# A change to a kernel

A Trainium2 kernel in Tile. Each change is traced through the code before it is run; then its result is given, and at the end why.

## The inputs

From the reference program:

~~~python
D_MODEL = 1024
BATCH = 1
SEQ = 2048
DEPTH = 1
GLA_WIDTH = D_MODEL // 2
DIFF_WIDTH = D_MODEL - GLA_WIDTH
GLA_HEADS = 4
GLA_DV = GLA_WIDTH // GLA_HEADS
GLA_DK = GLA_DV // 2
GLA_QK = GLA_HEADS * GLA_DK
GLA_GATE_RANK = 16
GLA_GATE_NORM = 16.0
GLA_CHUNK = 64
DIFF_HEADS = 4
DIFF_DV = DIFF_WIDTH // DIFF_HEADS
DIFF_DQK = DIFF_DV // 2
DIFF_QK = DIFF_HEADS * 2 * DIFF_DQK
Q_BLOCK = 128
ROPE_THETA = 10000.0
D_FF = 4 * D_MODEL
EPS = 1e-6
N_ADA = 6
PROJ_SIZES = (GLA_QK, GLA_QK, GLA_WIDTH, GLA_GATE_RANK, GLA_WIDTH, DIFF_QK, DIFF_QK, DIFF_WIDTH)
PROJ_WIDTH = sum(PROJ_SIZES)
kernel_name = "hybrid_gla_diffattn_parallel_block"
_drawn_inputs = setup_inputs
def setup_inputs(seed: int = 0) -> dict:
    key = jax.random.key(seed)
    ks = jax.random.split(key, 24)
    f32 = jnp.float32
    def nrm(k, shape, scale):
        return jax.random.normal(k, shape, f32) * scale
    def gain(k, shape):
        return 1.0 + 0.02 * jax.random.normal(k, shape, f32)
    offsets = jax.random.randint(ks[2], (BATCH, 1), 0, 1024, dtype=jnp.int32)
    positions = offsets + jnp.arange(SEQ, dtype=jnp.int32)[None, :]
    return {
        "x": nrm(ks[0], (BATCH, SEQ, D_MODEL), 1.0),
        "c": nrm(ks[1], (BATCH, D_MODEL), 1.0),
        "positions": positions,
        "ada_w": nrm(ks[3], (DEPTH, D_MODEL, N_ADA * D_MODEL), D_MODEL ** -0.5),
        "ada_b": nrm(ks[4], (DEPTH, N_ADA * D_MODEL), 0.02),
        "pre_norm_mix": gain(ks[5], (DEPTH, D_MODEL)),
        "post_norm_mix": gain(ks[6], (DEPTH, D_MODEL)),
        "w_in": nrm(ks[7], (DEPTH, D_MODEL, PROJ_WIDTH), D_MODEL ** -0.5),
        "gla_gate_w": nrm(ks[8], (DEPTH, GLA_GATE_RANK, GLA_QK), GLA_GATE_RANK ** -0.5),
        "gla_gate_b": nrm(ks[9], (DEPTH, GLA_QK), 0.1),
        "gla_norm": gain(ks[10], (DEPTH, GLA_DV)),
        "lambda_q1": nrm(ks[11], (DEPTH, DIFF_DQK), 0.1),
        "lambda_k1": nrm(ks[12], (DEPTH, DIFF_DQK), 0.1),
        "lambda_q2": nrm(ks[13], (DEPTH, DIFF_DQK), 0.1),
        "lambda_k2": nrm(ks[14], (DEPTH, DIFF_DQK), 0.1),
        "diff_norm": gain(ks[15], (DEPTH, DIFF_DV)),
        "w_out": nrm(ks[16], (DEPTH, D_MODEL, D_MODEL), D_MODEL ** -0.5),
        "pre_norm_mlp": gain(ks[17], (DEPTH, D_MODEL)),
        "post_norm_mlp": gain(ks[18], (DEPTH, D_MODEL)),
        "w_up": nrm(ks[19], (DEPTH, D_MODEL, D_FF), D_MODEL ** -0.5),
        "w_down": nrm(ks[20], (DEPTH, D_FF, D_MODEL), D_FF ** -0.5),
    }
def setup_inputs(seed=0):
    import zlib
    import numpy as np
    out = dict(_drawn_inputs(seed))
    spreads = {}
    factors = {'pre_norm_mix': 3.6,
     'post_norm_mix': 4.775,
     'gla_norm': 6.727,
     'lambda_k1': 4.77,
     'lambda_q2': 5.39,
     'lambda_k2': 7.916,
     'diff_norm': 8.0,
     'pre_norm_mlp': 5.91,
     'post_norm_mlp': 6.343}
    for name, (base, spread) in spreads.items():
        noise = np.random.default_rng([zlib.crc32(name.encode()), seed]).standard_normal(out[name].shape)
        drawn = base * np.exp(spread * noise) if base else spread * noise
        out[name] = __import__('jax').numpy.asarray(drawn.astype(out[name].dtype))
    for name, factor in factors.items():
        out[name] = (out[name] * factor).astype(out[name].dtype)
    return out
~~~

## The kernel

This version passes the check below. Parts that the changes do not touch are left out, as marked.

~~~python
import math
from contextlib import ExitStack
import concourse.bass as bass
import concourse.tile as tile
from concourse import mybir
from concourse.masks import make_identity
from concourse._compat import with_exitstack
F32 = mybir.dt.float32
F32R = mybir.dt.float32r
BF16 = mybir.dt.bfloat16
I32 = mybir.dt.int32
AF = mybir.ActivationFunctionType
ALU = mybir.AluOpType
AX = mybir.AxisListType
PSUM = bass.MemoryType.PSUM
DRAM = bass.MemoryType.DRAM
P = 128
S = 2048
D = 1024
NK = D // P
NH = 4
DFF = 4096
EPS = 1e-6
NT = S // 512
NTOK = S // P
# ... lines 26 to 31 stand in the diff
TWO_PI_2 = 0.0019340515136718750
TWO_PI_3 = 2.0 * math.pi - TWO_PI_1 - TWO_PI_2
MAGIC = 12582912.0
PI_LO = 3.1415925
@with_exitstack
def tile_hybrid_block(
    ctx, tc, x, c, pos, inv_freq, ada_w, ada_b, ada_g, pre_mix, post_mix, w_in, w_lr,
    gate_w, gate_b, gla_norm, lams, diff_norm, w_out, pre_mlp, post_mlp, w_up, w_down, out,
):
    nc = tc.nc
    dram = ctx.enter_context(tc.tile_pool(name="dram", bufs=1, space=DRAM))
    const = ctx.enter_context(tc.tile_pool(name="const", bufs=1))
    kS = [dram.tile([4, P, S], F32, name=f"kS{h}") for h in range(2)]
# ... lines 45 to 47 left out
    gvS = [dram.tile([P, 4, 512], F32, name=f"gvS{t}") for t in range(NT)]
    sogS = [dram.tile([P, NH, 512], F32, name=f"sogS{t}") for t in range(NT)]
    mixS = [dram.tile([P, 4, 2 * NH, 2, P], F32, name=f"mixS{t}") for t in range(NT)]
    gtS = [dram.tile([1, D], F32, name=f"gtS{i}") for i in range(2)]
    xnS = [dram.tile([P, D], F32, name=f"xnS{i}") for i in range(NTOK)]
    x1S = [dram.tile([P, D], F32, name=f"x1S{i}") for i in range(NTOK)]
    ident = const.tile([P, P], F32, name="ident")
    make_identity(nc, ident)
    ones = const.tile([P, P], F32, name="ones")
# ... lines 57 to 59 left out
    nc.gpsimd.affine_select(out=tri, in_=tri, pattern=[[1, P]], compare_op=ALU.is_ge, fill=0.0,
                            base=0, channel_multiplier=-1)
# ... lines 62 to 67 left out
    cols = const.tile([P, 48], F32, name="cols")
# ... lines 69 to 71 left out
    prem = const.tile([P, 2, NK], F32, name="prem")
    nc.sync.dma_start(prem[:, 0, :], pre_mix)
    nc.sync.dma_start(prem[:, 1, :], pre_mlp)
    gnc = const.tile([P, 2], F32, name="gnc")
    nc.sync.dma_start(gnc[:, 0:1], gla_norm)
    nc.sync.dma_start(gnc[:, 1:2], diff_norm)
    gbc = const.tile([P, 2], F32, name="gbc")
    nc.sync.dma_start(gbc, gate_b)
    ivf = const.tile([P, 1], F32, name="ivf")
    nc.sync.dma_start(ivf, inv_freq)
    gw2 = const.tile([32, 2, P], F32, name="gw2")
    nc.sync.dma_start(gw2[0:16], gate_w)
    nc.sync.dma_start(gw2[16:32], gate_w)
    lamt = const.tile([P, 4, 64], F32, name="lamt")
# ... lines 86 to 91 stand in the diff
        nc.scalar.activation(y, y, AF.Exp, scale=-0.5)
        v = pool.tile([P, n], F32, tag=tag + "v", name=tag + "v", bufs=2)
        nc.vector.tensor_scalar(v, ss, inv_n, EPS, op0=ALU.mult, op1=ALU.add)
        w = pool.tile([P, n], F32, tag=tag + "w", name=tag + "w", bufs=2)
        nc.vector.tensor_tensor(w, y, y, op=ALU.mult)
        nc.vector.scalar_tensor_tensor(w, w, -0.5, v, op0=ALU.mult, op1=ALU.mult)
        r = pool.tile([P, n], F32, tag=tag + "r", name=tag + "r", bufs=2)
        nc.vector.scalar_tensor_tensor(r, w, 1.5, y, op0=ALU.add, op1=ALU.mult)
        return r
    def load_norm(src, xp, xtag, xb):
        xts = []
        ss = xp.tile([P, 4], F32, tag="nss", name="nss", bufs=2)
        for i in range(4):
            xt = xp.tile([P, D], F32, tag=xtag, name="nx", bufs=xb)
            nc.sync.dma_start(xt, src[i])
            junk = xp.tile([P, D], BF16, tag="njunk", name="njunk", bufs=1)
            nc.scalar.activation(junk, xt, AF.Square, accum_out=ss[:, i:i + 1])
            xts.append(xt)
        r = rsqrt_col(xp, ss, 4, 1.0 / D, "nr")
        for i in range(4):
            nc.vector.tensor_scalar(xts[i], xts[i], r[:, i:i + 1], None, op0=ALU.mult)
        return xts
    def modulate(xts, a1, sh, hi, lo, tp, ttag, tb, pp, ptag, pb):
        for k in range(NK):
            ps = pp.tile([P, 512], F32, tag=ptag, name="ntr", bufs=pb)
            for i in range(4):
                nc.tensor.transpose(ps[:, i * P:(i + 1) * P], xts[i][:, k * P:(k + 1) * P], ident)
            hf = tp.tile([P, 512], F32, tag=ttag, name="nhf", bufs=tb)
            nc.scalar.activation(hf, ps, AF.Identity, bias=sh[:, k:k + 1], scale=a1[:, k:k + 1])
            nc.vector.tensor_copy(hi[:, k, :], hf)
            eng = nc.gpsimd if k % 2 else nc.vector
            eng.tensor_tensor(lo[:, k, :], hf, hi[:, k, :].bitcast(F32), op=ALU.subtract)
    def attention(tlist, sb, pw, pb, pp, tags, kb_, vb_, lag):
        steps = [(t, h, j) for t in tlist for h in range(NH) for j in range(4)]
        heads, qts, tiles, outs, rsd = {}, {}, {}, {}, {}
        dmask = sb.tile([P, 512], F32, tag="dmask", name="dmask", bufs=1)
        nc.gpsimd.memset(dmask, 0.0)
        nc.gpsimd.affine_select(out=dmask[:, 384:512], in_=dmask[:, 384:512], pattern=[[-1, P]],
                                compare_op=ALU.is_ge, fill=NEG, base=0, channel_multiplier=1)
# ... lines 131 to 138 left out
                    kt = sb.tile([P, 2, 512], F32R, tag="K", name="K", bufs=kb_)
                    nc.sync.dma_start(kt.bitcast(F32), rot_rows(kS, h, ci * 512, 512))
                    vt = sb.tile([P, 4, P], F32, tag="V", name="V", bufs=vb_)
# ... lines 142 to 160 left out
                ps = pp.tile([P, 512], F32, tag=tags["S"][0], name="S", bufs=tags["S"][1])
# ... lines 162 to 193 left out
                outs[t, h] = pp.tile([P, 4, P], F32, tag=tags["O"][0], name="O", bufs=tags["O"][1])
            nb = 4 * t + j + 1
            kbs = range(4 * g, min(4 * g + 4, nb))
            tp = pp.tile([P, 4, P], F32, tag=tags["T"][0], name="PT", bufs=tags["T"][1])
# ... lines 198 to 204 left out
        def finish(t, h):
# ... lines 206 to 214 left out
            gps = pp.tile([P, 4, P], F32, tag=tags["T"][0], name="dps", bufs=tags["T"][1])
            for j in range(4):
                nc.tensor.transpose(gps[:, j, :], on[:, j, :], ident)
            mo = sb.tile([P, 4, 2, P], F32R, tag="dmo", name="dmo", bufs=1)
# ... lines 219 to 223 left out
        for s in range(n + lag):
            cur = steps[s] if s < n else None
            old = steps[s - lag] if s >= lag else None
            if cur is not None:
                for a in range(3):
                    load(steps[min(s + a, n - 1)])
                tiles[cur] = ([sb.tile([P, pw], F32, tag="P", name="P", bufs=pb) for _ in range(2)],
                              [sb.tile([P, 4], F32, tag="nm", name="nm", bufs=8) for _ in range(2)],
                              sb.tile([P, 2, 2], F32, tag="sums", name="sums", bufs=4))
            nq = cur[0] + 1 if cur is not None else 0
            np_ = old[0] + 1 if old is not None else 0
            for ci in range(max(nq, np_)):
                if ci < nq:
                    qk(cur, ci)
                if ci < np_:
                    pv(old, ci)
                yield
            if cur is not None:
                softmax(cur)
            if old is not None:
                del tiles[old]
                if old[2] == 3:
                    finish(old[0], old[1])
    c0 = ExitStack()
# ... lines 248 to 254 stand in the diff
        return sb.tile(list(shape), dt, tag="tA", name=name, bufs=8)
    nc.scalar.preload_act_table_set("natural_log_exp_and_others")
    ca = const.tile([P, NK], F32, name="ca")
    nc.scalar.activation(ca, ccol, AF.Exp, scale=-1.0)
    nc.vector.tensor_scalar(ca, ca, 1.0, None, op0=ALU.add)
    nc.vector.reciprocal(ca, ca)
    nc.vector.tensor_tensor(ca, ca, ccol, op=ALU.mult)
    def rope_tables():
        for t in range(NT):
            pi = tA("posi", I32)
            nc.sync.dma_start(pi, pos[:, t * 512:(t + 1) * 512].partition_broadcast(P))
            ang = tA("ang")
# ... lines 267 to 283 left out
    def ada_chunk(j):
        acc = sb.tile([P, D], F32, tag="adacc", name="adacc", bufs=1)
        for k in range(NK):
            raw = sb.tile([P, D], F32, tag="wraw", name="adaraw", bufs=3)
# ... lines 288 to 302 left out
        rowb = sb.tile([P, D], F32, tag="wraw", name="rowb", bufs=3)
        gt = sb.tile([P, D], F32, tag="wraw", name="gt", bufs=3)
# ... lines 305 to 310 left out
        rowb2 = sb.tile([P, D], F32, tag="wraw", name="rowb2", bufs=3)
# ... lines 312 to 323 left out
    def run(g, n=None):
        while n is None or n > 0:
            if next(g, run) is run:
                return False
            n = None if n is None else n - 1
        return True
    def run_hp(g, n=None):
        with tc.high_priority(offset=HP):
            return run(g, n)
    hT = {}
    def norm_in(t):
        hi = sb.tile([P, NK, 512], F32R, tag="hThi", name="hThi", bufs=2)
        lo = sb.tile([P, NK, 512], F32R, tag="hTlo", name="hTlo", bufs=2)
        xts = load_norm([x[t * 512 + i * P:t * 512 + (i + 1) * P, :] for i in range(4)], sg, "nx", 4)
        modulate(xts, prem[:, 0, :], cols[:, 0:NK], hi, lo, sb, "tA", 8, pp, "C", 2)
        hT[t] = (hi, lo)
    def ada_cols_pe(j):
        ps = [ps_proj("adarow") for _ in range(2)]
        for k in range(NK):
            raw = sb.tile([P, D], F32, tag="wraw", name="adaraw", bufs=3)
            nc.sync.dma_start(raw, ada_w[k * P:(k + 1) * P, j * D:(j + 1) * D])
            for b in range(2):
                nc.tensor.matmul(ps[b][0:1, :], ca[:, k:k + 1], raw[:, b * 512:(b + 1) * 512], start=(k == 0),
                                 stop=(k == NK - 1))
        row = sb.tile([1, D], F32, tag="adacc", name="row", bufs=1)
        nc.vector.tensor_copy(row[:, 0:512], ps[0][0:1, :])
        nc.scalar.copy(row[:, 512:D], ps[1][0:1, :])
        pc = pp.tile([P, 512], F32, tag="B", name="adapc", bufs=2)
        for b in range(NK):
            nc.tensor.matmul(pc[:, b:b + 1], row[:, b * P:(b + 1) * P], ones[0:1, 0:1], start=True, stop=True)
        nc.vector.tensor_tensor(cols[:, j * NK:(j + 1) * NK], cols[:, j * NK:(j + 1) * NK], pc[:, 0:NK], op=ALU.add)
    run(ada_cols(1))
    make_a1(0, 1)
# ... lines 357 to 378 stand in the diff
    lam_s = sb.tile([P, 2], F32, tag="lam_s", name="lam_s", bufs=1)
    nc.vector.tensor_reduce(lam_s, lam_p, axis=AX.X, op=ALU.add)
    nc.scalar.activation(lam_s, lam_s, AF.Exp)
    nc.vector.tensor_tensor(neglam, lam_s[:, 1:2], lam_s[:, 0:1], op=ALU.subtract)
    nc.vector.tensor_scalar(neglam, neglam, -LAM_INIT, None, op0=ALU.add)
    nc.vector.tensor_scalar(gnc[:, 1:2], gnc[:, 1:2], 1.0 - LAM_INIT, None, op0=ALU.mult)
# ... lines 385 to 396 stand in the diff
            wlo += [wl[:, k, :] for k in range(4)]
        return whi, wlo
    def proj_t(w, cb, t):
        ps = ps_proj("projt")
        whi, wlo = w
        hi, lo = hT[t]
        cs = slice(cb * P, (cb + 1) * P)
        for k in range(NK):
            nc.tensor.matmul(ps, whi[k][:, cs], hi[:, k, :], start=(k == 0), stop=False)
            nc.tensor.matmul(ps, whi[k][:, cs], lo[:, k, :], start=False, stop=False)
            nc.tensor.matmul(ps, wlo[k][:, cs], hi[:, k, :], start=False, stop=(k == NK - 1))
        return ps
    def proj_n(w, t, i2):
        ps = ps_proj("projn")
        whi, wlo = w
        hi, lo = hT[t]
        for i in range(2):
            o = ps[:, i * 256:(i + 1) * 256]
            tk = slice((2 * i2 + i) * P, (2 * i2 + i + 1) * P)
            for k in range(NK):
                nc.tensor.matmul(o, hi[:, k, tk], whi[k], start=(k == 0), stop=False)
# ... lines 418 to 449 stand in the diff
            w = load_w(2 + q)
            for t in ts2:
                for i2 in range(2):
                    ps = proj_n(w, t, i2)
                    ev = tA("gvev", F32, (P, 2, 256))
                    nc.scalar.copy(ev.rearrange("p a b -> p (a b)"), ps)
                    nc.gpsimd.dma_start(gvS[t][:, 2 * i2:2 * i2 + 2, 256 * q:256 * q + 256], ev)
        for q in range(2):
            w = load_w(4 + q)
            for j in range(2):
                for t in ts2:
                    ps = proj_t(w, j, t)
                    ev = tA("ogev")
                    nc.scalar.activation(ev, ps, AF.Exp, scale=-1.0)
                    nc.scalar.activation(ev, ev, AF.Ln, bias=one_c)
                    nc.scalar.activation(ev, ev, AF.Exp, scale=-1.0)
                    nc.vector.tensor_tensor(ev, ps, ev, op=ALU.mult)
                    nc.gpsimd.dma_start(sogS[t][:, 2 * q + j, :], ev)
        w = load_w(0)
        for j in range(2):
            for t in ts2:
                ps = proj_t(w, j, t)
                nc.vector.scalar_tensor_tensor(E[t, j], ps, 0.125, E[t, j], op0=ALU.mult, op1=ALU.mult)
        w = load_w(1)
        for j in range(2):
# ... lines 475 to 488 stand in the diff
            kdT = sg.tile([P, 256], F32, tag="kdT", name="kdT", bufs=2)
            nc.scalar.copy(kdT, tps)
            AT = sg.tile([P, 2, 2, P], F32, tag="AT", name="AT", bufs=2)
            for hh in range(2):
                sps = pp.tile([P, 2, P], F32, tag="B", name="sps", bufs=2)
                r = slice(64 * hh, 64 * hh + 64)
                for j in range(2):
                    nc.tensor.matmul(sps[:, j, :], Ei[t, j][r, cs], E[t, j][r, cs], start=True, stop=True)
# ... lines 497 to 535 stand in the diff
            cosT[t] = sb.tile([P, 512], F32, tag="cosT", name="cosT", bufs=2)
            sinT[t] = sb.tile([P, 512], F32, tag="sinT", name="sinT", bufs=2)
            nc.sync.dma_start(cosT[t], ropeS[t][0])
            nc.sync.dma_start(sinT[t], ropeS[t][1])
        for p in range(4):
            w = load_w(6 + p)
            dst = qS if p < 2 else kS
            scale = 0.125 if p < 2 else 1.0
            for t in ts2:
                fab = []
                for cb in range(2):
                    ps = proj_t(w, cb, t)
                    f = tA("rf")
# ... lines 549 to 561 left out
                for g, src in ((0, r1), (1, fb)):
                    hi = sb.tile([P, 512], F32R, tag="rhi", name="rhi", bufs=2)
                    lo = sb.tile([P, 512], F32R, tag="rlo", name="rlo", bufs=2)
                    nc.vector.tensor_copy(hi, src)
                    nc.vector.tensor_tensor(lo, src, hi.bitcast(F32), op=ALU.subtract)
                    tk = slice(t * 512, (t + 1) * 512)
# ... lines 568 to 570 left out
        for q in range(2):
            w = load_w(10 + q)
            for t in ts2:
                for i2 in range(2):
# ... lines 575 to 580 left out
                    yield
    gates(0)
    gates(1)
    gla_proj((0, 1))
    dp, ga = diff_proj((0, 1)), gla((0, 1))
    while run_hp(ga, 1) | run(dp, 1):
        pass
    norm_in(2)
    norm_in(3)
    gates(2)
    gates(3)
    gla_proj((2, 3))
    dp, ga = diff_proj((2, 3)), gla((2, 3))
# ... lines 594 to 614 stand in the diff
    for k in range(NK):
        raw = sw.tile([P, D], F32, tag="wx", name="woraw", bufs=3)
        nc.gpsimd.dma_start(raw, w_out[k * P:(k + 1) * P, :])
        wh = sw.tile([P, D], F32R, tag=f"wohi{k}", name="wohi", bufs=1)
        wl = sw.tile([P, D], F32R, tag=f"wolo{k}", name="wolo", bufs=1)
        nc.scalar.copy(wh, raw)
        nc.vector.tensor_tensor(wl, raw, wh.bitcast(F32), op=ALU.subtract)
        wohi.append(wh)
        wolo.append(wl)
    def out_proj(tiles):
        for tk in tiles:
            mx = sw.tile([P, 2 * NH, 2, P], F32R, tag="mx", name="mx", bufs=2)
            nc.sync.dma_start(mx.bitcast(F32), mixS[tk // 4][:, tk % 4])
            xt = sw.tile([P, D], F32, tag="wx", name="wxt", bufs=3)
            nc.sync.dma_start(xt, x[tk * P:(tk + 1) * P, :])
# ... lines 630 to 637 stand in the diff
                    nc.tensor.matmul(yp, mx[:, k, 0, :], wolo[k][:, cs], start=False, stop=False)
                    nc.tensor.matmul(yp, mx[:, k, 1, :], wohi[k][:, cs], start=False, stop=(k == NK - 1))
                    if k % 2:
                        yield
                with tc.high_priority(offset=HP1):
                    junk = sw.tile([P, 512], BF16, tag="wjunk", name="wjunk", bufs=1)
                    nc.scalar.activation(junk, yp, AF.Square, accum_out=ss[:, b:b + 1])
                yps.append(yp)
            with tc.high_priority(offset=HP1):
                s1 = sw.tile([P, 1], F32, tag="ws1", name="ws1", bufs=2)
                nc.vector.tensor_tensor(s1, ss[:, 0:1], ss[:, 1:2], op=ALU.add)
                r = rsqrt_col(sw, s1, 1, 1.0 / D, "wr")
                yt = sw.tile([P, D], F32, tag="wx", name="wyt", bufs=3)
                for b in range(2):
                    cs = slice(512 * b, 512 * b + 512)
                    nc.vector.scalar_tensor_tensor(yt[:, cs], yps[b], r, gtg[:, cs], op0=ALU.mult, op1=ALU.mult)
                nc.gpsimd.tensor_tensor(xt, xt, yt, op=ALU.add)
                nc.gpsimd.dma_start(x1S[tk], xt)
                s2 = sw.tile([P, 1], F32, tag="ws2", name="ws2", bufs=2)
                nc.scalar.activation(yt, xt, AF.Square, accum_out=s2)
                r2 = rsqrt_col(sw, s2, 1, 1.0 / D, "wq")
# ... lines 659 to 664 stand in the diff
            run(op, 1)
        i += 1
    run(op)
    cA.close()
    c2 = ExitStack()
    sh = c2.enter_context(tc.tile_pool(name="p2h", bufs=2, side="right", reuse_waits="tile"))
    FC = 2
    def norm_mid(half, pp, ptag, pb):
        out_ = []
        for t in range(2):
            hi = sh.tile([P, NK, 512], F32R, tag=f"h2hi{t}", name="h2hi", bufs=1)
            lo = sh.tile([P, NK, 512], F32R, tag=f"h2lo{t}", name="h2lo", bufs=1)
            tk0 = 8 * half + 4 * t
            xts = []
            for i in range(4):
                xt = sh.tile([P, D], F32, tag="mraw", name="nx", bufs=4)
                nc.sync.dma_start(xt, xnS[tk0 + i])
                xts.append(xt)
# ... lines 683 to 691 stand in the diff
    nc.sync.dma_start(gtg, gtS[1].partition_broadcast(P))
    def split(raw, hi, lo):
        nc.scalar.copy(hi, raw)
        nc.vector.tensor_tensor(lo, raw, hi.bitcast(F32), op=ALU.subtract)
    def up(ff):
        raw = sh.tile([P, NK, P], F32, tag="mraw", name="upraw", bufs=4)
        nc.sync.dma_start(raw, w_up[ff])
        whi = sh.tile([P, NK, P], F32R, tag="uphi", name="uphi", bufs=2)
        wlo = sh.tile([P, NK, P], F32R, tag="uplo", name="uplo", bufs=2)
        split(raw, whi, wlo)
        ut = []
        for t in range(2):
            ps = pp.tile([P, 512], F32, tag="up", name="up", bufs=2)
            hi, lo = h2[t]
            for k in range(NK):
                nc.tensor.matmul(ps, whi[:, k, :], hi[:, k, :], start=(k == 0), stop=False)
                nc.tensor.matmul(ps, whi[:, k, :], lo[:, k, :], start=False, stop=False)
                nc.tensor.matmul(ps, wlo[:, k, :], hi[:, k, :], start=False, stop=(k == NK - 1))
            r = sm.tile([P, 512], F32, tag="relu", name="relu", bufs=2)
            nc.scalar.activation(r, ps, AF.Relu)
            nc.vector.tensor_tensor(r, r, r, op=ALU.mult)
            uhi = sm.tile([P, 512], F32R, tag="uhi", name="uhi", bufs=6)
            ulo = sm.tile([P, 512], F32R, tag="ulo", name="ulo", bufs=6)
            split(r, uhi, ulo)
            ut.append((uhi, ulo))
        return ut
    def down_w(ff):
        raw = sh.tile([P, D], F32, tag="mraw", name="dnraw", bufs=4)
        nc.sync.dma_start(raw, w_down[ff * P:(ff + 1) * P, :])
        dhi = sm.tile([P, D], F32R, tag="dnhi", name="dnhi", bufs=4)
# ... lines 722 to 727 stand in the diff
            us, wds = [], []
            for f in range(FC):
                us.append(up(fc * FC + f))
                wds.append(down_w(fc * FC + f))
# ... lines 732 to 737 stand in the diff
                    cs = slice(512 * b, 512 * b + 512)
                    ps = pp.tile([P, 512], F32, tag="dn", name="dn", bufs=4)
                    for f in range(FC):
                        uhi, ulo = us[f][i // 4]
                        dhi, dlo = wds[f]
                        nc.tensor.matmul(ps, uhi[:, tk], dhi[:, cs], start=(f == 0), stop=False)
                        nc.tensor.matmul(ps, uhi[:, tk], dlo[:, cs], start=False, stop=False)
                        nc.tensor.matmul(ps, ulo[:, tk], dhi[:, cs], start=False, stop=(f == FC - 1))
                    if fc == 0:
                        nc.scalar.copy(yacc[i][:, cs], ps)
# ... lines 748 to 767 stand in the diff
    0.17782793939113617, 0.1333521455526352, 0.10000000149011612, 0.07498941570520401, 0.05623412877321243,
    0.04216964915394783, 0.03162277862429619, 0.0237137358635664, 0.017782794311642647, 0.01333521492779255,
    0.009999999776482582, 0.007498942315578461, 0.005623413249850273, 0.0042169648222625256,
    0.003162277862429619, 0.0023713738191872835, 0.0017782794311642647, 0.0013335214462131262,
    0.0010000000474974513, 0.0007498941849917173, 0.000562341301701963, 0.00042169648804701865,
    0.0003162277862429619, 0.0002373713848291114, 0.00017782794020604342, 0.0001333521504420787,
]
def _layout(inputs):
    import numpy as np
    g = {k: np.asarray(v) for k, v in inputs.items()}
    col = lambda a, n: np.ascontiguousarray(a.reshape(n, P).T)
# ... lines 779 to 789 left out
    gq, gk, gv, lr, og, dq, dk, dv = np.split(w, [256, 512, 1024, 1040, 1552, 2064, 2576], axis=1)
# ... lines 791 to 809 left out
def kernel(**inputs):
# ... lines 811 to 818 left out
    for name in _INS:
        a = laid[name]
        arrays[f"in_{name}_dram"] = a
        args.append(nc.dram_tensor(f"in_{name}_dram", a.shape, _mybir.dt.from_np(a.dtype), kind="ExternalInput").ap())
    for i, (shape, dtype) in enumerate(_OUTS):
        dt = _mybir.dt.from_np(_np.dtype(dtype))
        args.append(nc.dram_tensor(f"out_{i}_dram", shape, dt, kind="ExternalOutput").ap())
# ... lines 826 to 830 left out
~~~

## The check

Each version is built for the chip and then run in the instruction-level simulator with its race detector on. The run must end, and the outputs must be finite and agree with the reference within bounds. A version can fail by a data race, a semaphore race, a deadlock, NaN or inf, wrong values, a read of memory that it has not written, or a refusal by the build. The simulator fills memory that was never written with NaN and refuses most reads of bytes that still belong to an earlier tile. Tile gives a tile its slot at its first write; tiles of one tag take their slots in the order in which the code first writes them, while other ready work may be reordered; a deadlock over slots is found when the kernel is built.

## Change 1, to the kernel above

~~~diff
--- before.py
+++ after.py
@@ -26,6 +26,11 @@
 LAM_INIT = 0.8 - 0.6 * math.exp(-0.3 * 0)
 GNORM = 16.0
 NEG = -3.0e38
+HALVES = (64, 32, 16, 8, 4, 2, 1)
+MIN_DECAY = 1.0e-17
+MIN_LOG16 = -45.0 * 16.0
+AT0 = 2
+W0 = 8
 HP = 0
 HP1 = 0
 TWO_PI_1 = 6.28125
@@ -86,6 +91,7 @@
     nc.sync.dma_start(lamt, lams.partition_broadcast(P))
     ca = const.tile([P, NK], F32, name="ca")
     neglam = const.tile([P, 1], F32, name="neglam")
+    ebt = const.tile([P, NT, 2, 4], F32, name="ebt")
     def rsqrt_col(pool, ss, n, inv_n, tag):
         y = pool.tile([P, n], F32, tag=tag + "y", name=tag + "y", bufs=2)
         nc.scalar.activation(y, ss, AF.Ln, scale=inv_n, bias=eps_c)
@@ -248,7 +254,8 @@
     cG = ExitStack()
     sb = c0.enter_context(tc.tile_pool(name="p0", bufs=2, side="left"))
     sg = cG.enter_context(tc.tile_pool(name="p0g", bufs=2, side="right"))
-    pp = c0.enter_context(tc.tile_pool(name="p0ps", bufs=1, space=PSUM))
+    cps = ExitStack()
+    pp = cps.enter_context(tc.tile_pool(name="p0ps", bufs=1, space=PSUM))
     def ps_proj(name):
         return pp.tile([P, 512], F32, tag="A", name=name, bufs=2)
     def tA(name, dt=F32, shape=(P, 512)):
@@ -357,22 +364,24 @@
     ada_cols_pe(0)
     norm_in(0)
     norm_in(1)
-    lraw = sb.tile([P, NK, 16], F32, tag="wraw", name="lraw", bufs=3)
-    nc.sync.dma_start(lraw, w_lr)
-    lw1 = sg.tile([P, NK, 32], F32R, tag="lw1", name="lw1", bufs=1)
-    lw2 = sg.tile([P, NK, 32], F32R, tag="lw2", name="lw2", bufs=1)
-    nc.vector.memset(lw2.bitcast(F32), 0.0)
-    nc.vector.tensor_copy(lw1[:, :, 0:16], lraw)
-    nc.vector.tensor_copy(lw2[:, :, 0:16], lraw)
-    nc.vector.tensor_tensor(lw1[:, :, 16:32], lraw, lw1[:, :, 0:16].bitcast(F32), op=ALU.subtract)
-    rst = sg.tile([P, 512], F32, tag="rst", name="rst", bufs=1)
-    nc.vector.memset(rst, 1.0)
-    nc.vector.memset(rst.rearrange("p (c n) -> p c n", n=P)[:, :, 0:1], 0.0)
-    states = []
-    for i in range(2):
-        st = sg.tile([P, 2, 2, P], F32, tag=f"state{i}", name=f"state{i}", bufs=1)
-        nc.vector.memset(st, 0.0)
-        states.append(st)
+    def gla_consts(pool, lraw):
+        nc.sync.dma_start(lraw, w_lr)
+        lw1 = pool.tile([P, NK, 32], F32R, tag="lw1", name="lw1", bufs=1)
+        lw2 = pool.tile([P, NK, 32], F32R, tag="lw2", name="lw2", bufs=1)
+        nc.vector.memset(lw2.bitcast(F32), 0.0)
+        nc.vector.tensor_copy(lw1[:, :, 0:16], lraw)
+        nc.vector.tensor_copy(lw2[:, :, 0:16], lraw)
+        nc.vector.tensor_tensor(lw1[:, :, 16:32], lraw, lw1[:, :, 0:16].bitcast(F32), op=ALU.subtract)
+        rst = pool.tile([P, 512], F32, tag="rst", name="rst", bufs=1)
+        nc.vector.memset(rst, 1.0)
+        nc.vector.memset(rst.rearrange("p (c n) -> p c n", n=P)[:, :, 0:1], 0.0)
+        states = []
+        for i in range(2):
+            st = pool.tile([P, 2, 2, P], F32, tag=f"state{i}", name=f"state{i}", bufs=1)
+            nc.vector.memset(st, 0.0)
+            states.append(st)
+        return lw1, lw2, rst, states
+    glac = gla_consts(sg, sb.tile([P, NK, 16], F32, tag="wraw", name="lraw", bufs=3))
     lam_p = sb.tile([P, 2, 64], F32, tag="lam_p", name="lam_p", bufs=1)
     nc.vector.tensor_tensor(lam_p[:, 0, :], lamt[:, 0, :], lamt[:, 1, :], op=ALU.mult)
     nc.vector.tensor_tensor(lam_p[:, 1, :], lamt[:, 2, :], lamt[:, 3, :], op=ALU.mult)
@@ -385,12 +394,14 @@
     rest = ada_rest()
     def load_w(p):
         run(rest, 2)
+        return split_w(p, sb, 3)
+    def split_w(p, pool, nb):
         whi, wlo = [], []
         for hf in range(2):
-            raw = sb.tile([P, 4, 256], F32, tag="wraw", name="wraw", bufs=3)
+            raw = pool.tile([P, 4, 256], F32, tag="wraw", name="wraw", bufs=nb)
             nc.sync.dma_start(raw, w_in[p, :, 4 * hf:4 * hf + 4, :])
-            wh = sb.tile([P, 4, 256], F32R, tag="whi", name="whi", bufs=3)
-            wl = sb.tile([P, 4, 256], F32R, tag="wlo", name="wlo", bufs=3)
+            wh = pool.tile([P, 4, 256], F32R, tag="whi", name="whi", bufs=nb)
+            wl = pool.tile([P, 4, 256], F32R, tag="wlo", name="wlo", bufs=nb)
             nc.scalar.copy(wh, raw)
             nc.vector.tensor_tensor(wl, raw, wh.bitcast(F32), op=ALU.subtract)
             whi += [wh[:, k, :] for k in range(4)]
@@ -418,32 +429,35 @@
                 nc.tensor.matmul(o, hi[:, k, tk], wlo[k], start=False, stop=False)
                 nc.tensor.matmul(o, lo[:, k, tk], whi[k], start=False, stop=(k == NK - 1))
         return ps
-    E, Ei, ebt = {}, {}, {}
-    def gates(t):
+    def gate_scan(t, consts, pool, ta):
         hi, lo = hT[t]
+        lw1, lw2, rst = consts[0:3]
         ps = ps_proj("lrps")
         for k in range(NK):
             nc.tensor.matmul(ps[0:32, :], lw1[:, k, :], hi[:, k, :], start=(k == 0), stop=False)
             nc.tensor.matmul(ps[0:32, :], lw2[:, k, :], lo[:, k, :], start=False, stop=(k == NK - 1))
-        lrT = sg.tile([32, 512], F32, tag="lrT", name="lrT", bufs=1)
+        lrT = pool.tile([32, 512], F32, tag="lrT", name="lrT", bufs=1)
         nc.vector.tensor_copy(lrT, ps[0:32, :])
-        eb = sg.tile([P, 2, 4], F32, tag="eb", name="eb", bufs=4)
-        ebt[t] = eb
         for j in range(2):
             zp = ps_proj("zps")
             nc.tensor.matmul(zp, gw2[:, j, :], lrT, start=True, stop=True)
-            za, zm, b16 = tA("za"), tA("zm"), tA("b16")
+            za, zm, b16 = ta("za"), ta("zm"), ta("b16")
             nc.scalar.activation(za, zp, AF.Abs, bias=gbc[:, j:j + 1])
             nc.vector.tensor_scalar(zm, zp, gbc[:, j:j + 1], 0.0, op0=ALU.add, op1=ALU.min)
             nc.scalar.activation(za, za, AF.Exp, scale=-1.0)
             nc.scalar.activation(za, za, AF.Ln, bias=one_c)
             nc.vector.tensor_tensor(zm, zm, za, op=ALU.subtract)
             nc.vector.tensor_tensor_scan(b16, rst, zm, 0.0, op0=ALU.mult, op1=ALU.add)
+            yield j, b16
+    E, Ei = {}, {}
+    def gates(t):
+        for j, b16 in gate_scan(t, glac, sg, tA):
+            nc.vector.tensor_scalar(b16, b16, MIN_LOG16, None, op0=ALU.max)
             e1 = sg.tile([P, 512], F32, tag="qd", name="qd", bufs=4)
             e2 = sg.tile([P, 512], F32, tag="kd", name="kd", bufs=4)
             nc.scalar.activation(e1, b16, AF.Exp, scale=1.0 / GNORM)
             nc.scalar.activation(e2, b16, AF.Exp, scale=-1.0 / GNORM)
-            nc.vector.tensor_copy(eb[:, j, :], e1.rearrange("p (c n) -> p c n", n=P)[:, :, P - 1])
+            nc.vector.tensor_copy(ebt[:, t, j, :], e1.rearrange("p (c n) -> p c n", n=P)[:, :, P - 1])
             E[t, j], Ei[t, j] = e1, e2
     def gla_proj(ts2):
         for q in range(2):
@@ -475,14 +489,50 @@
             for t in ts2:
                 ps = proj_t(w, j, t)
                 nc.vector.tensor_tensor(Ei[t, j], ps, Ei[t, j], op=ALU.mult)
+    def gla_in(ck, pool, nb):
+        t, ci = ck // 4, ck % 4
+        gv = pool.tile([P, 512], F32, tag="gv", name="gv", bufs=nb)
+        nc.sync.dma_start(gv, gvS[t][:, ci, :])
+        sog = pool.tile([P, NH, P], F32, tag="sog", name="sog", bufs=nb)
+        nc.sync.dma_start(sog, sogS[t][:, :, ci * P:(ci + 1) * P])
+        return gv, sog
+    def gla_mix(qd, kdT, AT, gv, state, tag):
+        ops = pp.tile([P, NH, P], F32, tag=tag, name="ops", bufs=2)
+        for j in range(2):
+            for hh in range(2):
+                nc.tensor.matmul(ops[:, 2 * j + hh, :], qd[j], state[:, j, hh, :], start=True, stop=False)
+                nc.tensor.matmul(ops[:, 2 * j + hh, :], AT[:, j, hh, :],
+                                 gv[:, (2 * j + hh) * P:(2 * j + hh + 1) * P], start=False, stop=True)
+        ups = pp.tile([P, 2, 2, P], F32, tag="C", name="ups", bufs=2)
+        for j in range(2):
+            nc.tensor.matmul(ups[:, j, :, :], kdT[:, j * P:(j + 1) * P], gv[:, 256 * j:256 * j + 256],
+                             start=True, stop=True)
+        return ops, ups
+    def gla_norm_out(ops, pool):
+        ss = pool.tile([P, NH], F32, tag="gss", name="gss", bufs=2)
+        for h in range(NH):
+            junk = pool.tile([P, P], BF16, tag="gjunk", name="gjunk", bufs=1)
+            nc.scalar.activation(junk, ops[:, h, :], AF.Square, accum_out=ss[:, h:h + 1])
+        rr = rsqrt_col(pool, ss, NH, 1.0 / P, "gr")
+        on = pool.tile([P, NH, P], F32, tag="on", name="on", bufs=1)
+        nc.vector.tensor_tensor(on, ops, rr.unsqueeze(2).broadcast_to([P, NH, P]), op=ALU.mult)
+        return on
+    def gla_store(ck, on, sog, pool):
+        gps = pp.tile([P, NH, P], F32, tag="C", name="gps", bufs=2)
+        for h in range(NH):
+            nc.tensor.transpose(gps[:, h, :], on[:, h, :], ident)
+        mf = pool.tile([P, NH, P], F32, tag="mf", name="mf", bufs=1)
+        nc.vector.scalar_tensor_tensor(mf, gps, gnc[:, 0:1], sog, op0=ALU.mult, op1=ALU.mult)
+        mo = pool.tile([P, NH, 2, P], F32R, tag="mo", name="mo", bufs=1)
+        nc.vector.tensor_copy(mo[:, :, 0, :], mf)
+        nc.vector.tensor_tensor(mo[:, :, 1, :], mf, mo[:, :, 0, :].bitcast(F32), op=ALU.subtract)
+        nc.gpsimd.dma_start(mixS[ck // 4][:, ck % 4, 0:NH, :, :], mo.bitcast(F32))
     def gla(ts2):
+        states = glac[3]
         for ck in range(4 * ts2[0], 4 * ts2[0] + 8):
             t, ci = ck // 4, ck % 4
             cs = slice(ci * P, (ci + 1) * P)
-            gv = sg.tile([P, 512], F32, tag="gv", name="gv", bufs=2)
-            nc.sync.dma_start(gv, gvS[t][:, ci, :])
-            sog = sg.tile([P, NH, P], F32, tag="sog", name="sog", bufs=2)
-            nc.sync.dma_start(sog, sogS[t][:, :, cs])
+            gv, sog = gla_in(ck, sg, 2)
             tps = pp.tile([P, 256], F32, tag="C", name="tps", bufs=2)
             for j in range(2):
                 nc.tensor.transpose(tps[:, j * P:(j + 1) * P], Ei[t, j][:, cs], ident)
@@ -497,39 +547,88 @@
                 nc.vector.tensor_tensor(AT[:, :, hh, :], sps, tri.unsqueeze(1).broadcast_to([P, 2, P]), op=ALU.mult)
             yield
             state, ns = states[ck % 2], states[(ck + 1) % 2]
-            ops = pp.tile([P, NH, P], F32, tag="D", name="ops", bufs=2)
-            for j in range(2):
-                for hh in range(2):
-                    nc.tensor.matmul(ops[:, 2 * j + hh, :], E[t, j][:, cs], state[:, j, hh, :], start=True, stop=False)
-                    nc.tensor.matmul(ops[:, 2 * j + hh, :], AT[:, j, hh, :],
-                                     gv[:, (2 * j + hh) * P:(2 * j + hh + 1) * P], start=False, stop=True)
-            ups = pp.tile([P, 2, 2, P], F32, tag="C", name="ups", bufs=2)
-            for j in range(2):
-                nc.tensor.matmul(ups[:, j, :, :], kdT[:, j * P:(j + 1) * P], gv[:, 256 * j:256 * j + 256],
-                                 start=True, stop=True)
+            ops, ups = gla_mix([E[t, j][:, cs] for j in range(2)], kdT, AT, gv, state, "D")
             for hh in range(2):
                 r = slice(64 * hh, 64 * hh + 64)
                 nc.vector.tensor_tensor(ns[r, :, hh, :], state[r, :, hh, :], ups[r, :, hh, :], op=ALU.add)
             for j in range(2):
-                nc.vector.tensor_scalar(ns[:, j, :, :], ns[:, j, :, :], ebt[t][:, j, ci:ci + 1], None, op0=ALU.mult)
-            ss = sg.tile([P, NH], F32, tag="gss", name="gss", bufs=2)
-            for h in range(NH):
-                junk = sg.tile([P, P], BF16, tag="gjunk", name="gjunk", bufs=1)
-                nc.scalar.activation(junk, ops[:, h, :], AF.Square, accum_out=ss[:, h:h + 1])
-            rr = rsqrt_col(sg, ss, NH, 1.0 / P, "gr")
-            on = sg.tile([P, NH, P], F32, tag="on", name="on", bufs=1)
-            nc.vector.tensor_tensor(on, ops, rr.unsqueeze(2).broadcast_to([P, NH, P]), op=ALU.mult)
+                nc.vector.tensor_scalar(ns[:, j, :, :], ns[:, j, :, :], ebt[:, t, j, ci:ci + 1], None, op0=ALU.mult)
+            on = gla_norm_out(ops, sg)
             yield
-            gps = pp.tile([P, NH, P], F32, tag="C", name="gps", bufs=2)
-            for h in range(NH):
-                nc.tensor.transpose(gps[:, h, :], on[:, h, :], ident)
-            mf = sg.tile([P, NH, P], F32, tag="mf", name="mf", bufs=1)
-            nc.vector.scalar_tensor_tensor(mf, gps, gnc[:, 0:1], sog, op0=ALU.mult, op1=ALU.mult)
-            mo = sg.tile([P, NH, 2, P], F32R, tag="mo", name="mo", bufs=1)
-            nc.vector.tensor_copy(mo[:, :, 0, :], mf)
-            nc.vector.tensor_tensor(mo[:, :, 1, :], mf, mo[:, :, 0, :].bitcast(F32), op=ALU.subtract)
-            nc.gpsimd.dma_start(mixS[t][:, ci, 0:NH, :, :], mo.bitcast(F32))
+            gla_store(ck, on, sog, sg)
             yield
+    def gla_any(tq, gn, gcon, masks):
+        def ta(name):
+            return gn.tile([P, 512], F32, tag=name, name=name, bufs=2)
+        hi = gn.tile([P, NK, 512], F32R, name="hThi")
+        lo = gn.tile([P, NK, 512], F32R, name="hTlo")
+        xts = load_norm([x[tq * 512 + i * P:tq * 512 + (i + 1) * P, :] for i in range(4)], gn, "nx", 4)
+        modulate(xts, prem[:, 0, :], cols[:, 0:NK], hi, lo, gn, "nhf", 2, pp, "C", 2)
+        hT[tq] = (hi, lo)
+        b16s = [b for _, b in gate_scan(tq, gcon, gn, ta)]
+        qr, kr = [], []
+        for p, dst, sc in ((0, qr, 0.125), (1, kr, 1.0)):
+            w = split_w(p, gn, 2)
+            for j in range(2):
+                d = gn.tile([P, 512], F32, tag=f"raw{p}{j}", name="raw")
+                nc.scalar.activation(d, proj_t(w, j, tq), AF.Copy, scale=sc)
+                dst.append(d)
+        states = gcon[3]
+        for ck in range(4 * tq, 4 * tq + 4):
+            cs = slice((ck % 4) * P, (ck % 4 + 1) * P)
+            gv, sog = gla_in(ck, gn, 1)
+            AT = gn.tile([P, 2, 2, P], F32, tag="AT", name="AT")
+            kdT = gn.tile([P, 256], F32, tag="kdT", name="kdT")
+            tps = pp.tile([P, 256], F32, tag="C", name="tps", bufs=2)
+            qd, eb = [], []
+            for j in range(2):
+                b = b16s[j][:, cs]
+                def scores(qq, kk, mask, first):
+                    for hh in range(2):
+                        r = slice(64 * hh, 64 * hh + 64)
+                        sps = pp.tile([P, P], F32, tag="B", name="sps", bufs=2)
+                        nc.tensor.matmul(sps, kk[r], qq[r], start=True, stop=True)
+                        if first:
+                            nc.vector.tensor_tensor(AT[:, j, hh, :], sps, mask, op=ALU.mult)
+                        else:
+                            tm = gn.tile([P, P], F32, tag="tm", name="tm", bufs=2)
+                            nc.vector.tensor_tensor(tm, sps, mask, op=ALU.mult)
+                            nc.vector.tensor_tensor(AT[:, j, hh, :], AT[:, j, hh, :], tm, op=ALU.add)
+                scores(qr[j][:, cs], kr[j][:, cs], ident, True)
+                for i, h in enumerate(HALVES):
+                    e = gn.tile([P, P // (2 * h), 2 * h], F32, tag="e", name="e", bufs=2)
+                    bv = b.rearrange("p (a c) -> p a c", c=2 * h)
+                    nc.vector.tensor_tensor(e, bv, bv[:, :, h - 1:h].broadcast_to([P, P // (2 * h), 2 * h]),
+                                            op=ALU.subtract)
+                    e = e.rearrange("p a c -> p (a c)")
+                    nc.scalar.activation(e, e, AF.Abs)
+                    nc.scalar.activation(e, e, AF.Exp, scale=-1.0 / GNORM)
+                    qe = gn.tile([P, P], F32, tag="qe", name="qe", bufs=2)
+                    ke = gn.tile([P, P], F32, tag="ke", name="ke", bufs=2)
+                    nc.vector.tensor_tensor(qe, qr[j][:, cs], e, op=ALU.mult)
+                    nc.vector.tensor_tensor(ke, kr[j][:, cs], e, op=ALU.mult)
+                    scores(qe, ke, masks[:, i, :], False)
+                d = gn.tile([P, P], F32, tag="e", name="d", bufs=2)
+                nc.vector.tensor_scalar(d, b, b[:, P - 1:P], None, op0=ALU.subtract)
+                nc.scalar.activation(d, d, AF.Exp, scale=-1.0 / GNORM)
+                nc.vector.tensor_tensor(d, d, kr[j][:, cs], op=ALU.mult)
+                nc.tensor.transpose(tps[:, j * P:(j + 1) * P], d, ident)
+                q_ = gn.tile([P, P], F32, tag=f"qdec{j}", name="qdec")
+                nc.scalar.activation(q_, b, AF.Exp, scale=1.0 / GNORM)
+                b_ = gn.tile([P, 1], F32, tag=f"ebc{j}", name="ebc")
+                nc.vector.tensor_copy(b_, q_[:, P - 1:P])
+                nc.vector.tensor_tensor(q_, q_, qr[j][:, cs], op=ALU.mult)
+                qd.append(q_)
+                eb.append(b_)
+            nc.vector.tensor_copy(kdT, tps)
+            state, ns = states[ck % 2], states[(ck + 1) % 2]
+            ops, ups = gla_mix(qd, kdT, AT, gv, state, "A")
+            for j in range(2):
+                nc.vector.tensor_scalar(ns[:, j, :, :], state[:, j, :, :], eb[j], None, op0=ALU.mult)
+            for hh in range(2):
+                r = slice(64 * hh, 64 * hh + 64)
+                nc.vector.tensor_tensor(ns[r, :, hh, :], ns[r, :, hh, :], ups[r, :, hh, :], op=ALU.add)
+            gla_store(ck, gla_norm_out(ops, gn), sog, gn)
     def diff_proj(ts2):
         cosT, sinT = {}, {}
         for t in ts2:
@@ -594,21 +693,38 @@
     while run_hp(ga, 3):
         run(dp, 1)
     cG.close()
+    fm = const.tile([P, 1], F32, name="fm")
+    nc.vector.tensor_reduce(fm, ebt.rearrange("p a b c -> p (a b c)"), axis=AX.X, op=ALU.min)
+    nc.vector.tensor_scalar(fm, fm, MIN_DECAY, None, op0=ALU.is_lt)
+    fps = pp.tile([P, 512], F32, tag="A", name="fps", bufs=2)
+    nc.tensor.matmul(fps[0:1, 0:1], fm, ones[:, 0:1], start=True, stop=True)
+    fi = const.tile([1, 1], I32, name="fi")
+    nc.vector.tensor_copy(fi, fps[0:1, 0:1])
     cA = ExitStack()
     sa = cA.enter_context(tc.tile_pool(name="pA0", bufs=2, side="right", reuse_waits="tile"))
-    at = attention((0, 1), sa, 1024, 6, pp, {"S": ("B", 2), "O": ("D", 2), "T": ("C", 2)}, 3, 3, 2)
-    while run_hp(at, 4) | run(dp, 1):
-        pass
+    atags = {"S": ("B", 2), "O": ("D", 2), "T": ("C", 2)}
+    at = attention((0, 1), sa, 1024, 6, pp, atags, 3, 3, 2)
+    while run(dp, 1):
+        run_hp(at, AT0)
     run(rest)
-    cA.close()
     c0.close()
+    with tc.tile_pool(name="gc", bufs=1, side="left", reuse_waits="tile") as gc:
+        flag = nc.values_load(fi[0:1, 0:1], min_val=0, max_val=P)
+        with tc.If(flag > 0):
+            gcon = gla_consts(gc, gc.tile([P, NK, 16], F32, name="lraw"))
+            masks = gc.tile([P, len(HALVES), P], F32, name="masks")
+            nc.vector.memset(masks, 1.0)
+            for i, h in enumerate(HALVES):
+                mv = masks[:, i, :].rearrange("p (a c) -> p a c", c=2 * h)
+                nc.vector.memset(mv[:, :, 0:h], 0.0)
+                nc.gpsimd.affine_select(out=mv, in_=mv, pattern=[[-2 * h, P // (2 * h)], [0, 2 * h]],
+                                        compare_op=ALU.is_ge, fill=0.0, base=0, channel_multiplier=1)
+                nc.gpsimd.affine_select(out=mv, in_=mv, pattern=[[2 * h, P // (2 * h)], [0, 2 * h]],
+                                        compare_op=ALU.is_ge, fill=0.0, base=h - 1, channel_multiplier=-1)
+            for t in range(NT):
+                gla_any(t, gc, gcon, masks)
     c1 = ExitStack()
-    cA = ExitStack()
     sw = c1.enter_context(tc.tile_pool(name="p1w", bufs=2, side="left", reuse_waits="tile"))
-    sa = cA.enter_context(tc.tile_pool(name="pA1", bufs=2, side="right", reuse_waits="tile"))
-    pp = c1.enter_context(tc.tile_pool(name="p1ps", bufs=1, space=PSUM, reuse_waits="tile"))
-    at = attention((2, 3), sa, S, 6, pp, {"S": ("S", 3), "O": ("O", 2), "T": ("T", 1)}, 5, 5, 2)
-    run(at, 3)
     gtg = sw.tile([P, D], F32, tag="gtg", name="gtg", bufs=1)
     nc.gpsimd.dma_start(gtg, gtS[0].partition_broadcast(P))
     wohi, wolo = [], []
@@ -630,8 +746,7 @@
             yps = []
             ss = sw.tile([P, 2], F32, tag="wss", name="wss", bufs=2)
             for b in range(2):
-                yp = pp.tile([P, 512], F32, tag=("S" if tk > 12 and tk % 2 else "Y"), name="Y",
-                             bufs=(3 if tk > 12 and tk % 2 else 2))
+                yp = pp.tile([P, 512], F32, tag=("B" if tk > 12 and tk % 2 else "A"), name="Y", bufs=2)
                 cs = slice(512 * b, 512 * b + 512)
                 for k in range(NK):
                     nc.tensor.matmul(yp, mx[:, k, 0, :], wohi[k][:, cs], start=(k == 0), stop=False)
@@ -659,6 +774,13 @@
                 nc.vector.tensor_scalar(yt, xt, r2, None, op0=ALU.mult)
                 nc.gpsimd.dma_start(xnS[tk], yt)
     op = out_proj(range(12))
+    run(at, W0)
+    while run(at, 2):
+        run(op, 1)
+    cA.close()
+    cA = ExitStack()
+    sa = cA.enter_context(tc.tile_pool(name="pA1", bufs=2, side="right", reuse_waits="tile"))
+    at = attention((2, 3), sa, S, 6, pp, atags, 5, 5, 2)
     i = 0
     while run(at, 1):
         if i < 48 or i % 4:
@@ -683,9 +805,10 @@
             modulate(xts, prem[:, 1, :], cols[:, 24:32], hi, lo, sh, "nhf", 2, pp, ptag, pb)
             out_.append((hi, lo))
         return out_
-    h2 = norm_mid(0, pp, "O", 2)
+    h2 = norm_mid(0, pp, "D", 2)
     run(out_proj(range(12, 16)))
     c1.close()
+    cps.close()
     pp = c2.enter_context(tc.tile_pool(name="p2ps", bufs=1, space=PSUM, reuse_waits="tile"))
     sm = c2.enter_context(tc.tile_pool(name="p2m", bufs=2, side="left", reuse_waits="tile"))
     gtg = sm.tile([P, D], F32, tag="gtg", name="gtg", bufs=1)
@@ -722,6 +845,32 @@
         dlo = sm.tile([P, D], F32R, tag="dnlo", name="dnlo", bufs=4)
         split(raw, dhi, dlo)
         return dhi, dlo
+    def load_x1(ti, half):
+        xt = (sh if half else sm).tile([P, D], F32, tag="mraw" if half else "fx", name="x1t", bufs=4 if half else 1)
+        nc.sync.dma_start(xt, x1S[ti])
+        return xt
+    def final(ti, ya, xts):
+        half = ti // 8
+        xt = xts.pop(ti) if ti in xts else load_x1(ti, half)
+        ss = sm.tile([P, 2], F32, tag="fss", name="fss", bufs=2)
+        for b in range(2):
+            junk = sm.tile([P, 512], BF16, tag="fjunk", name="fjunk", bufs=1)
+            nc.scalar.activation(junk, ya[:, 512 * b:512 * b + 512], AF.Square, accum_out=ss[:, b:b + 1])
+        s1 = sm.tile([P, 1], F32, tag="fs1", name="fs1", bufs=2)
+        nc.vector.tensor_tensor(s1, ss[:, 0:1], ss[:, 1:2], op=ALU.add)
+        r = rsqrt_col(sm, s1, 1, 1.0 / D, "fr")
+        for b in range(2):
+            cs = slice(512 * b, 512 * b + 512)
+            nc.vector.scalar_tensor_tensor(ya[:, cs], ya[:, cs], r, gtg[:, cs], op0=ALU.mult, op1=ALU.mult)
+            eng = nc.vector if ti == NTOK - 1 else nc.gpsimd
+            eng.tensor_tensor(xt[:, cs], xt[:, cs], ya[:, cs], op=ALU.add)
+            if ti == NTOK - 1:
+                nc.sync.dma_start(out[ti * P:(ti + 1) * P, cs], xt[:, cs])
+        if ti < NTOK - 1:
+            nc.sync.dma_start(out[ti * P:(ti + 1) * P, :], xt)
+        if half and ti + 4 < NTOK:
+            xts[ti + 4] = load_x1(ti + 4, half)
+    xts = {}
     for half in range(2):
         yacc = [sm.tile([P, D], F32, tag=f"yacc{i}", name="yacc", bufs=1) for i in range(8)]
         for fc in range(32 // FC):
@@ -732,6 +881,9 @@
             last = fc == 32 // FC - 1
             if last and half == 0:
                 h2 = norm_mid(1, pp, "ntr", 2)
+            if last and half:
+                for ti in range(8, 12):
+                    xts[ti] = load_x1(ti, half)
             for i in range(8):
                 tk = slice((i % 4) * P, (i % 4) * P + P)
                 for b in range(2):
@@ -748,20 +900,7 @@
                     else:
                         nc.vector.tensor_tensor(yacc[i][:, cs], yacc[i][:, cs], ps, op=ALU.add)
                 if last:
-                    ti = 8 * half + i
-                    ss = sm.tile([P, 1], F32, tag="fss", name="fss", bufs=2)
-                    junk = sm.tile([P, D], BF16, tag="fjunk", name="fjunk", bufs=1)
-                    nc.scalar.activation(junk, yacc[i], AF.Square, accum_out=ss)
-                    r = rsqrt_col(sm, ss, 1, 1.0 / D, "fr")
-                    for b in range(2):
-                        cs = slice(512 * b, 512 * b + 512)
-                        xt = sm.tile([P, 512], F32, tag="fx", name="fx", bufs=2)
-                        nc.sync.dma_start(xt, x1S[ti][:, cs])
-                        nc.vector.scalar_tensor_tensor(yacc[i][:, cs], yacc[i][:, cs], r, gtg[:, cs], op0=ALU.mult,
-                                                       op1=ALU.mult)
-                        eng = nc.vector if ti == NTOK - 1 else nc.gpsimd
-                        eng.tensor_tensor(xt, xt, yacc[i][:, cs], op=ALU.add)
-                        nc.sync.dma_start(out[ti * P:(ti + 1) * P, cs], xt)
+                    final(8 * half + i, yacc[i], xts)
     c2.close()
 _INV_FREQ = [
     1.0, 0.7498942017555237, 0.5623413324356079, 0.4216965138912201, 0.3162277638912201, 0.23713736236095428,
~~~

### Trace

1. Hunks in order.
 - Constants: HALVES, MIN_DECAY, MIN_LOG16, AT0=2, W0=8.
 - `ebt` becomes a const tile [P,4,2,4].
 - PSUM pool `p0ps` moves to ExitStack `cps` and outlives `c0`.
 - `gla_consts`, `split_w`, `gate_scan`, `gla_in`, `gla_mix`, `gla_norm_out` and `gla_store` are factored out. `gates` gains a clamp.
 - `gla_any` is a new fallback path on pool `gc`, tags A/B/C.
 - `fm`, `fps`, `fi` and a `tc.If(flag > 0)` are new.
 - Attention (0,1) is spread over the dp loop (AT0), then `run(at, W0)`, then a loop with `out_proj`. Attention (2,3) starts after it, on banks B/D/C.
 - Y moves to tags A/B, and `norm_mid(0)` to D.
 - The tail becomes `load_x1`/`final`, with prefetch into `mraw`.

2. PSUM banks. Tags A, B, C and D have 2 buffers each, each one bank ([P,512] fp32 is 2 KiB). That makes 8 banks, all of PSUM. `p2ps` opens only after `cps.close()`. Could Y meet attention on one tag? Attention uses B, D and C, while Y uses A for tk ≤ 12 and even tk. Tag B serves only tk 13 and 15, after `at` is drained. Closed.

3. Flag. Does every `ebt` column have a writer before `fm` reads it? `gates(0..3)` each write `ebt[:, t, j, :]` for j = 0, 1, which is all 32 columns. `is_lt` yields 0 or 1. The matmul of `fm` [128,1] with `ones[:, 0:1]` sums over partitions into one fp32 word, and VectorE copies it from PSUM to an int32 in SBUF. GpSimd is not involved with PSUM. Legal.

4. Is the If body entered? A chunk decay is exp(sum of 128 log-sigmoids / 16). The logits have order-one spread, so the exponent is near -6 to -10. That is far above ln(1e-17) ≈ -39, so the flag is 0. The clamp at -720 (÷16 = -45) is also inactive, so the values are unchanged.

5. The If body must still build. `split_w` with nb=2 holds two halves, released after `proj_t`. `b16` has 2 buffers for two j. `tps` holds one C slot until the `kdT` copy, and `ups` and `gps` follow it. `ops` takes A. O tiles of the suspended attention sit in D, which the body never asks for. The AT writes start with `first=True` on each (j, hh). No slot cycle shows.

6. `gc` space: hThi 16 + hTlo 16 + nx 16 + njunk 2 + nhf 4 + za/zm/b16 12 + wraw/whi/wlo 24 + raw 8 + masks 3.5 + states 4 + the rest about 28, in all about 133 KiB. The old `p0` held hThi/hTlo 64 + weights 36 + tA 16 + adacc 4 + cos/sin/rhi/rlo 16 = 136 KiB beside the same `pA0`. The new peak is no larger.

7. Tail. Four `mraw` slots hold x1 tiles 8..11, loaded after both up() and both down_w() of the last fc. Tile 12 is loaded after `final(8)` issues its store and takes that slot. The consumer precedes the next allocation in program order. No cycle.

8. New interleaving: does `out_proj` read `mixS` before `finish` writes it, in the code's order? Tile derives dependencies from traced order, so a read traced before its writer is never held for it.
 - Yields of attention (0,1): s = 0..15 give 1 each, 16. s = 16..31 give 2 each, 32. s = 32, 33 give 2 each, 4. Total 52. `finish(0,3)` runs after s = 17, after 16 + 4 = 20 yields, on call 21.
 - dp: `run_hp(ga, 3)` succeeds 8 times (24 yields), taking 8 dp yields. The printed `yield` in the q/t/i2 loop gives 8. Lines 568 to 570 are left out; one yield per (p, t) there would give 8 more. On that count R = 8 trips remain, with 16 `at` yields.
 - `run(at, 8)` makes 24, and the first `run(at, 2)` makes 26 before op call 1. 26 ≥ 21, so tile 0 finds all four heads. This closes, and the size of W0 fits that count: 16 alone would be short of 20.

9. Op calls in that loop: 52 - 24 = 28 yields remain, so `run(at, 2)` succeeds 14 times and op gets 14 calls. Each tile has 2 × 4 = 8 yields, so tile m loads `mx` in call 8m+1. Tile 4 is call 33, after `at` (0,1) is drained. Closed.

10. Second attention, (2,3). s = 0..15 give 3 yields each, 48. s = 16, 17 give 4 each. `finish(2,3)` runs on `at` call 57. Tile 8 loads `mixS[2][:, 0]`, all eight heads, in op call 65.
 - In `while run(at, 1): if i < 48 or i % 4: run(op, 1)`, op has 14 + 48 = 62 calls after i = 47. i = 48 is skipped; i = 49, 50, 51 are calls 63, 64, 65.
 - At i = 51 `at` has had 52 calls, in s = 16. Head 3 of t = 2 is not finished.
 - So the `mx` load of tile 8 is traced before the write of head 3 into `mixS[2]`. The old start gave op no lead and `at` three calls: call 65 fell at i = 70 with 74 `at` calls.

11. How firm is it? With R dp trips, the lead is 22 - R. Safety needs lead + 54 < 65, so R ≥ 12. R rests on the left-out lines; two yields per (p, t) would give R = 16 and no fault. W0 points to the smaller count.

12. Consequence: `mixS[2]` is a bufs=1 DRAM tile whose head 3 bytes have no earlier writer; GLA writes only `0:NH`. The load of `mx` reads the NaN fill there. Tile orders the later store after the read, so it is not a race.

13. Weighing: banks, spaces, the If and the tail close. The early load of `mixS[2]` by tile 8 is certain on every schedule if R is 8 and absent if R ≥ 12. The more likely count has the output projection's load reading NaN fill first.

Verdict before the run: it produces NaN or inf (chance of passing: 42 in 100).

### Result

The version passed the check.

## Why change 1 passed

A near version deadlocked:

~~~text
DeadlockException: Deadlock detected!
Tile V_7179 (needed by I-7180, InstDMACopy from kernel.py::147) is waiting for a slot of tag 'V' (without tag= or offset=, a tile's tag is its name) of pool 'pA0' (bufs=3); all of that tag's slots are held by V_6716, V_6720, V_7175.
Tile ops_7949 (needed by I-7340, BassTileConditionalBlock from kernel.py::711) is waiting for a slot of tag 'D' of pool 'p0ps' (bufs=2); only 1 of that tag's slots is held (by O_7199), but this control-flow block can't start until as many are free as its body uses.
[cut]
~~~

From that version to this one:

~~~diff
--- before.py
+++ after.py
@@ -29,4 +29,5 @@
 HALVES = (64, 32, 16, 8, 4, 2, 1)
 MIN_DECAY = 1.0e-17
+MIN_LOG16 = -45.0 * 16.0
 AT0 = 2
 W0 = 8
@@ -452,4 +453,5 @@
     def gates(t):
         for j, b16 in gate_scan(t, glac, sg, tA):
+            nc.vector.tensor_scalar(b16, b16, MIN_LOG16, None, op0=ALU.max)
             e1 = sg.tile([P, 512], F32, tag="qd", name="qd", bufs=4)
             e2 = sg.tile([P, 512], F32, tag="kd", name="kd", bufs=4)
@@ -495,6 +497,6 @@
         nc.sync.dma_start(sog, sogS[t][:, :, ci * P:(ci + 1) * P])
         return gv, sog
-    def gla_mix(qd, kdT, AT, gv, state, pool):
-        ops = pp.tile([P, NH, P], F32, tag="D", name="ops", bufs=2)
+    def gla_mix(qd, kdT, AT, gv, state, tag):
+        ops = pp.tile([P, NH, P], F32, tag=tag, name="ops", bufs=2)
         for j in range(2):
             for hh in range(2):
@@ -546,5 +548,5 @@
             yield
             state, ns = states[ck % 2], states[(ck + 1) % 2]
-            ops, ups = gla_mix([E[t, j][:, cs] for j in range(2)], kdT, AT, gv, state, sg)
+            ops, ups = gla_mix([E[t, j][:, cs] for j in range(2)], kdT, AT, gv, state, "D")
             for hh in range(2):
                 r = slice(64 * hh, 64 * hh + 64)
@@ -621,5 +623,5 @@
             nc.vector.tensor_copy(kdT, tps)
             state, ns = states[ck % 2], states[(ck + 1) % 2]
-            ops, ups = gla_mix(qd, kdT, AT, gv, state, gn)
+            ops, ups = gla_mix(qd, kdT, AT, gv, state, "A")
             for j in range(2):
                 nc.vector.tensor_scalar(ns[:, j, :, :], state[:, j, :, :], eb[j], None, op0=ALU.mult)
~~~

The riskiest place is the `tc.If(flag > 0)` block, traced while attention (0,1) is suspended. Its `outs[t, h]` tile takes tag D through `"O": ("D", 2)` and is normally held until `finish`, which is traced after the block.

The rule comes from the message: a control-flow block "can't start until as many are free as its body uses". The near version's `gla_mix` took `tag="D"` for both callers. Inside the block, four chunks for each of four t rotate through both D slots. O_7199 held one, so the block could not start. V_7179 waits on V slots whose remaining readers likely lie after the block (likely: the message names the holders, not their readers).

This version passes the tag. `gla` keeps "D", and `gla_any` calls `gla_mix(qd, kdT, AT, gv, state, "A")`. Tag A has no attention tile. Its earlier users include the `adarow` tiles, projections, gate tiles and `fps`, which `fi` reads before the block; Y is traced later. The body's B and C tiles did not block either, as the build shows.

The `MIN_LOG16` clamp does not bear on slots. A clamped chunk decays by exp(-45), about 3e-20, below `MIN_DECAY`, so it raises the flag. Whether the test enters the block is not shown by the result.

On a chip. No chip run of this version is shown, and a pass in the simulator leaves that open.

The trace in hindsight. The false link in steps 8 to 11 is the choice of R = 8; the NaN of step 12, the weighing of step 13 and the verdict rest on it. "One yield per (p, t) there would give 8 more" is a guess at unprinted lines, and "W0 points to the smaller count" turned it into a finding. `W0 = 8` is no evidence: R = 16 also runs, with 32 + 8 = 40 of the 52 attention yields used before the loop shared with `out_proj` and a lead of 6. The recount confirms the conditional arithmetic: `mx` of tile 8 is op call 65, `finish(2,3)` is call 57, and R ≥ 12 is needed. The printed lines leave R open, so they support a question, not a verdict of NaN. The pass shows no such NaN; the actual R is not printed.

Step 5 did reach the deciding fact, "D, which the body never asks for", but in one line, without the rule that the whole block waits for its slots.

Step 4's exponent of -6 to -10 ignores `'pre_norm_mix': 3.6`, which widens the logits. The flag stayed unproven.

To carry over. When a Tile conditional is traced while a generator is suspended, list the tiles still held across it and compare their tags with the number of slots the body uses. A yield count that depends on unprinted lines supports only a conditional finding.
